# A change to a kernel

A Trainium2 kernel in Tile. Each change is traced through the code before it is run; then its result is given, and at the end why.

## The inputs

From the reference program:

~~~python
D_MODEL = 1024
BATCH = 1
SEQ = 512
DEPTH = 2
N_HEADS = 16
HEAD_DIM = 64
ATTN_WIDTH = N_HEADS * HEAD_DIM
DILATED_PATTERNS = ((128, 1), (512, 4), (2048, 16))
N_GROUPS = len(DILATED_PATTERNS)
FOX_Q_BLOCK = 128
ROT_DIM = HEAD_DIM // 4
ROPE_THETA = 500000.0
D_FF = -(-8 * D_MODEL // (3 * 256)) * 256
RMS_EPS = 1e-6
NEG_INF = -1e30
N_MIXERS = 2
N_A_LAYERS = (DEPTH + 1) // 2
N_B_LAYERS = DEPTH // 2
N_LRU = (DEPTH + 1) // 2
N_RET = DEPTH // 2
D_RNN = 3 * D_MODEL // 2
N_GATE_BLOCKS = 16
BLOCK_W = D_RNN // N_GATE_BLOCKS
CONV_W = 4
C_RG = 8.0
RET_HEADS = D_MODEL // 256
QK_HEAD = 256
V_HEAD = 2 * QK_HEAD
QK_DIM = RET_HEADS * QK_HEAD
V_DIM = RET_HEADS * V_HEAD
CHUNK = 128
ROPE_BASE = 10000.0
GN_EPS = 1e-5
_drawn_inputs = setup_inputs
def setup_inputs(seed=0):
    out = dict(first_inputs(seed))
    for name, value in second_inputs(seed + 1).items():
        if name != "x":
            out[name + "_2"] = value
    return out
def setup_inputs(seed=0):
    import zlib
    import numpy as np
    out = dict(_drawn_inputs(seed))
    spreads = {}
    factors = {'a_norm': 3.685, 'b_norm': 3.298, 'lru_b_a_2': 8.0, 'lru_b_x_2': 7.492}
    for name, (base, spread) in spreads.items():
        noise = np.random.default_rng([zlib.crc32(name.encode()), seed]).standard_normal(out[name].shape)
        drawn = base * np.exp(spread * noise) if base else spread * noise
        out[name] = __import__('jax').numpy.asarray(drawn.astype(out[name].dtype))
    for name, factor in factors.items():
        out[name] = (out[name] * factor).astype(out[name].dtype)
    return out
~~~

## The kernel

This version passes the check below.

~~~python
import math
from contextlib import ExitStack, contextmanager
import numpy as np
import concourse.bass as bass
import concourse.tile as tile
from concourse import bass_isa, mybir
from concourse._compat import with_exitstack
F32 = mybir.dt.float32
F32R = mybir.dt.float32r
AF = mybir.ActivationFunctionType
ALU = mybir.AluOpType
RED = bass_isa.ReduceOp
P = 128
S = 512
HALF = S // 2
D = 1024
KC = D // P
NPAIR = 8
NF = 22
DFF = NF * P
DRNN = 1536
NCH = DRNN // P
RMS_EPS = 1e-6
GN_EPS = 1e-5
NEG = -1e30
UNIT = 1024
_PAR = {}
_npar = 0
for _name, _n in (
    ("a_norm", 8), ("ffn0", 8), ("b_norm", 8), ("ffn1", 8), ("final", 8), ("pre0", 8),
    ("post0", 8), ("pre1", 8), ("post1", 8), ("conv_w", 48), ("conv_b", 12), ("b_a", 12),
    ("b_x", 12), ("lam", 12), ("b_f", 16),
):
    _PAR[_name] = (_npar, _n)
    _npar += _n
NPAR = _npar
_CST = {}
_ncst = 0
for _name, _n in (
    ("ident", 128), ("ones", 128), ("tri", 128), ("mask0", 384), ("mask1", 128), ("mask2", 128),
    ("foxmask", 512), ("rotc", 512), ("rots", 512), ("cos", 512), ("sin", 512), ("decay", 2048),
):
    _CST[_name] = (_ncst, _n)
    _ncst += _n
NCST = _ncst
NKEEP = 384
NUNITS = 352 + 12 + 16 + 8
PSB = {"mm": 3, "sc": 2, "pv": 2, "sm": 1}
CYCLE = ("mm", "sc", "pv", "mm", "sc", "pv", "mm")
@with_exitstack
def block_kernel(ctx: ExitStack, tc: tile.TileContext, xT, wall, par_d, cst_d, outT, rec):
    nc = tc.nc
    V, A, G, T = nc.vector, nc.scalar, nc.gpsimd, nc.tensor
    keep = ctx.enter_context(tc.tile_pool(name="keep", bufs=1))
    hp = ctx.enter_context(tc.tile_pool(name="hp", bufs=1))
    wp = ctx.enter_context(tc.tile_pool(name="wp", bufs=3))
    small = ctx.enter_context(tc.tile_pool(name="small", bufs=6))
    pp = ctx.enter_context(tc.tile_pool(name="pp", bufs=1, space=bass.MemoryType.PSUM))
    uid = [0]
    where = {}
    def nm(s):
        uid[0] += 1
        return f"{s}{uid[0]}"
    @contextmanager
    def room(name, **tags):
        with tc.tile_pool(name=name, bufs=1) as pool:
            was = {t: where.get(t) for t in tags}
            for t, n in tags.items():
                where[t] = (pool, n)
            yield
            where.update(was)
    def gen(tag, dt=F32, cols=S):
        pool, n = where[tag]
        return pool.tile([P, cols], dt, tag=tag, name=nm(tag), bufs=n)
    ctx.enter_context(room("base", x=16, t=5, c=4, n=4))
    turn = [0]
    def psum(tag="mm"):
        if tag == "any":
            turn[0] += 1
            tag = CYCLE[turn[0] % len(CYCLE)]
        return pp.tile([P, S], F32, tag=tag, name=nm("ps"), bufs=PSB[tag])
    def sm(n):
        return small.tile([P, n], F32, tag=f"sm{n}", name=nm("sm"))
    def f32(t):
        return t.bitcast(F32)
    units = {}
    wpos = [0]
    def issue(u, n=UNIT):
        if u in units or u >= NUNITS:
            return
        hi = wp.tile([P, UNIT], F32R, tag="wh", name=nm("wh"))
        lo = wp.tile([P, UNIT], F32R, tag="wl", name=nm("wl"))
        third = where.get("third") if u % 3 == 2 else None
        units[u] = (hi, lo)
        if third == "x":
            n = S
        elif not third:
            raw = wp.tile([P, UNIT], F32, tag="wr", name=nm("wr"), bufs=2)
        for c in range(0, UNIT, n):
            cs = slice(c, c + n)
            if third:
                raw = gen(third, cols=n)
            r = raw if third else raw[:, cs]
            nc.sync.dma_start(r, wall[u][:, cs])
            A.copy(hi[:, cs], r)
            V.tensor_tensor(lo[:, cs], r, f32(hi[:, cs]), ALU.subtract)
            yield
    def wget(spec, width=P):
        a = wpos[0]
        wpos[0] += width
        u, c = a // UNIT, a % UNIT
        assert c + width <= UNIT
        rec.append((a, width, spec))
        for n in range(3):
            for _ in issue(u + n):
                pass
        hi, lo = units[u]
        return hi[:, c : c + width], lo[:, c : c + width]
    def wblk(name, k, c0, width=P):
        return wget((name, k * P, c0), width)
    def mm3(o, w, x, start, stop):
        T.matmul(o, w[0], x[0], start=start, stop=False)
        T.matmul(o, w[0], x[1], start=False, stop=False)
        T.matmul(o, w[1], x[0], start=False, stop=stop)
    def proj(name, c0, xs, tag="any", o=None, tok=None):
        first = o is None
        if first:
            o = psum(tag)
        n = len(xs)
        for k in range(n):
            w = wblk(name, k, c0)
            if tok is None:
                mm3(o, w, xs[k], k == 0, k == n - 1)
            else:
                ts_ = slice(tok * HALF, (tok + 1) * HALF)
                mm3(o[:, ts_], w, [x[:, ts_] for x in xs[k]], k == 0 and first, k == n - 1 and not first)
        return o
    cst = keep.tile([P, NKEEP], F32, tag="cst", name="cst")
    par = keep.tile([P, NPAR], F32, tag="par", name="par")
    def C(name):
        o, n = _CST[name]
        return cst[:, o : o + n]
    def pcol(name, i):
        o, _ = _PAR[name]
        return par[:, o + i : o + i + 1]
    ident, ones = C("ident"), C("ones")
    h = [hp.tile([P, S], F32, tag=f"h{k}", name=f"h{k}") for k in range(KC)]
    one = keep.tile([P, 1], F32, tag="one", name="one")
    V.memset(one, 1.0)
    A.sqrt(one, one)
    first = issue(0, S)
    next(first)
    nc.sync.dma_start(par, par_d)
    for k in range(KC):
        if k == 4:
            next(first)
        nc.sync.dma_start(h[k], xT[k * P : (k + 1) * P, :])
    list(issue(1))
    def load_const(name, i=0, tag="c", cols=S, q=nc.gpsimd):
        o, _ = _CST[name]
        t = gen(tag, cols=cols)
        q.dma_start(t, cst_d[:, o + i * S : o + i * S + cols])
        return t
    nc.sync.dma_start(cst, cst_d[:, :NKEEP])
    def split(src, gcol, tag):
        hi = gen(tag, F32R)
        lo = gen(tag, F32R)
        split_to((hi, lo), src, gcol)
        return hi, lo
    made = [None]
    def last_act():
        return made[0].ins
    def split_to(parts, src, gcol, sl=slice(None)):
        hi, lo, src = parts[0][:, sl], parts[1][:, sl], src[:, sl]
        if gcol is None:
            A.copy(hi, src)
            V.tensor_tensor(lo, src, f32(hi), ALU.subtract)
        else:
            made[0] = A.activation(hi, src, AF.Copy, scale=gcol)
            V.scalar_tensor_tensor(lo, src, gcol, f32(hi), ALU.mult, ALU.subtract)
    class SumSq:
        def __init__(self, n=S, eng=G):
            self.acc, self.n, self.eng = None, n, eng
        def add(self, src, scale=None, last=False):
            sq = gen("n")[:, : self.n]
            if scale is None:
                A.activation(sq, src, AF.Square)
            else:
                A.activation(sq, src, AF.Square, scale=scale)
            if self.acc is None:
                self.acc = sq
            elif last:
                self.acc = self.acc, sq
            else:
                self.eng.tensor_tensor(self.acc, self.acc, sq, ALU.add)
    def colsums(accs, perm=False):
        o = psum("sm")
        ls, n = [], 0
        for parts in accs:
            parts = parts if isinstance(parts, tuple) else (parts,)
            for a in parts:
                m = a.shape[1] // P
                ls += [(n + t, a[:, t * P : (t + 1) * P]) for t in range(m)]
                if perm:
                    v = a.rearrange("p (l c) -> p c l", c=4)
                    ls += [(n + 4 + c, v[:, c, :]) for c in range(4)]
            n += m + (4 if perm else 0)
        for i, (t, l) in enumerate(ls):
            T.matmul(o[:, t : t + 1], l, ones[:, 0:1], start=(i == 0), stop=(i == len(ls) - 1), skip_group_check=True)
        return o[:, :n]
    def rsqrt_cols(v, n):
        s = sm(8)[:, :n]
        A.sqrt(s, v)
        r = sm(8)[:, :n]
        V.reciprocal(r, s)
        t = sm(8)[:, :n]
        V.tensor_tensor(t, r, r, ALU.mult)
        V.tensor_tensor(t, t, v, ALU.mult)
        V.tensor_scalar(t, t, -0.5, 1.5, ALU.mult, ALU.add)
        r2 = small.tile([P, 8], F32, tag="rc", name=nm("rc"))[:, :n]
        V.tensor_tensor(r2, r, t, ALU.mult)
        return r2
    def bcast(rc, rb):
        n = rb.shape[1] // P
        dg = gen("n")
        for t in range(n):
            V.tensor_scalar(dg[:, t * P : (t + 1) * P], ident, rc[:, t : t + 1], None, ALU.mult)
        o = psum("sm")
        T.matmul(o[:, : n * P], ones, dg[:, : n * P], start=True, stop=True)
        A.copy(rb, o[:, : n * P])
        return rb
    class Factor:
        def __init__(self, acc, n, eps, perm=False, rb=None, tag="c"):
            self.args = acc, n, eps, perm
            self.rb, self.tag = rb, tag
        def one(self):
            acc, n, eps, perm = self.args
            o = colsums([acc], perm)
            m = o.shape[1]
            v = sm(8)[:, :m]
            V.tensor_scalar(v, o, 1.0 / n, eps, ALU.mult, ALU.add)
            self.rc = rsqrt_cols(v, m)
            return self
        def two(self):
            if self.rb is None:
                self.rb = gen(self.tag)
            bcast(self.rc, self.rb)
            return self
    xs = []
    ss = SumSq(eng=V)
    for k in range(KC):
        xs.append(split(h[k], pcol("a_norm", k), "x"))
    with tc.issue_after(last_act()):
        for k in range(KC):
            ss.add(h[k])
    fac = Factor(ss.acc, D, RMS_EPS, perm=True)
    rotc, rots = load_const("rotc", q=nc.sync), load_const("rots", q=nc.sync)
    shuf = [8 + i for i in range(8)] + list(range(8)) + list(range(16, 32))
    def pv_(t):
        return t.rearrange("p (l c) -> p c l", c=4)
    def cv_(t):
        return t.rearrange("p (c l) -> p c l", c=4)
    def rot_evac(o, permuted):
        a, b = gen("t"), gen("t")
        V.tensor_tensor(a, o, rotc, ALU.mult)
        V.stream_shuffle(b, o, shuf)
        G.tensor_tensor(b, b, rots, ALU.mult)
        q = gen("q")
        if permuted:
            V.tensor_tensor(cv_(q), pv_(a), pv_(b), ALU.add)
        else:
            V.tensor_tensor(q, a, b, ALU.add)
        return q
    def v_tile(tag, n, ws, order, rcol):
        vt = gen(tag, cols=4 * n * 192)
        v4 = vt.rearrange("p (t q x) -> p t q x", t=4, x=192)
        for t in range(4):
            G.memset(v4[:, t, :, 64:128], 1.0)
        po = [psum(), psum()]
        for k in range(KC):
            w = wget((ws, k), 256)
            for t in range(4):
                l = [(pv_(x)[:, t, :] if order else x[:, t * P : (t + 1) * P]) for x in xs[k]]
                mm3(po[t // 2][:, (t % 2) * 256 : (t % 2 + 1) * 256], l, w, k == 0 and t % 2 == 0, k == KC - 1 and t % 2 == 1)
        for t in range(4):
            src = po[t // 2][:, (t % 2) * 256 : (t % 2 + 1) * 256].rearrange("p (q e d) -> p q e d", q=n, e=2)
            dst = v4[:, t].rearrange("p q (e d) -> p q e d", e=3)[:, :, 0:3:2, :]
            A.activation(dst, src, AF.Copy, scale=rcol(t))
        return v4
    def finish(pvps):
        rd, ov = gen("u"), gen("u")
        A.copy(rd[0:64], pvps[0][64:128])
        A.copy(rd[64:128], pvps[1][0:64])
        V.reciprocal(rd, rd)
        V.tensor_tensor(ov[0:64], pvps[0][0:64], rd[0:64], ALU.mult)
        V.tensor_tensor(ov[64:128], pvps[1][64:128], rd[64:128], ALU.mult)
        return ov
    def resid(m, o, gname, ss, xs):
        V.tensor_tensor(h[m], o, h[m], ALU.add)
        if xs is not None:
            xs.append(split(h[m], pcol(gname, m), "x"))
            ss.add(h[m])
    def out_part(name, ys, k0, k1, gname=None, ss=None, xs=None):
        for m in range(KC):
            o = psum()
            for k in range(k0, k1):
                mm3(o, wblk(name, k, m * P), ys[k], k == k0, k == k1 - 1)
            resid(m, o, gname, ss, xs)
    room1 = room("p1", o=12, q=10, v0=2, v1=2, s=2, u=5, mk=1)
    room1.__enter__()
    mk = load_const("mask0", tag="mk", cols=640, q=nc.sync)
    mask0, mask1, mask2 = mk[:, :384], mk[:, 384:512], mk[:, 512:640]
    ovT = []
    v0 = None
    W4 = (64, 64, 64, 32)
    def qk_proj(p):
        out = {}
        for g in (1, 2, 0):
            tq, tk = {1: ("mm", "mm"), 2: ("mm", "sc"), 0: ("sc", "pv")}[g] if p == 0 else ("mm", "mm")
            q = proj("a_w_in", g * 3072 + p * P, xs, tq)
            if p == 0 and g == 1:
                fac.one()
            k = proj("a_w_in", g * 3072 + 1024 + p * P, xs, tk)
            if p == 0 and g == 1:
                fac.two()
                V.tensor_tensor(rotc, rotc, fac.rb, ALU.mult)
                V.tensor_tensor(rots, rots, fac.rb, ALU.mult)
            out[g] = rot_evac(q, True), rot_evac(k, g > 0)
        return out
    def scores(qk):
        ps_ = []
        for hh in range(2):
            r = slice(64 * hh, 64 * hh + 64)
            s = gen("s", cols=1920)
            s1, s2, sa, sb = s[:, 0:512], s[:, 512:1024], s[:, 1024:1536], s[:, 1536:1920]
            for g, dst, mk in ((1, s1, mask1), (2, s2, mask2)):
                o = psum("sc")
                q, k = qk[g]
                for c in range(4):
                    cs = slice(c * P, (c + 1) * P)
                    T.matmul(o[:, cs], k[r, cs], q[r, cs], start=(c == 0), stop=(c == 3), skip_group_check=True)
                V.scalar_tensor_tensor(
                    dst.rearrange("p (c l) -> p c l", c=4), cv_(o), 0.125,
                    mk.unsqueeze(1).to_broadcast([P, 4, P]), ALU.mult, ALU.add)
            q0, k0 = qk[0]
            qv = cv_(q0)
            oa, ob = psum("sc"), psum("sc")
            for j in range(4):
                o, c0 = ((oa, 0), (oa, 256), (ob, 0), (ob, 256))[j]
                w = W4[j]
                T.matmul(o[:, c0 : c0 + 4 * w].rearrange("p (c l) -> p c l", c=4), k0[r, j * P : (j + 1) * P],
                         qv[r, :, 32 * j : 32 * j + w], start=(j % 2 == 0), stop=(j % 2 == 1), skip_group_check=True)
            V.scalar_tensor_tensor(
                sa.rearrange("p (j x) -> p j x", j=2), oa.rearrange("p (j x) -> p j x", j=2), 0.125,
                mask0[:, :256].unsqueeze(1).to_broadcast([P, 2, 256]), ALU.mult, ALU.add)
            V.scalar_tensor_tensor(sb, ob[:, :384], 0.125, mask0, ALU.mult, ALU.add)
            mx = gen("u")
            V.tensor_tensor(mx, s1, s2, ALU.max)
            mv = cv_(mx)
            sj = [s[:, 1024 + 256 * j : 1024 + 256 * j + 4 * W4[j]].rearrange("p (c l) -> p c l", c=4) for j in range(4)]
            for j in range(4):
                m_ = mv[:, :, 32 * j : 32 * j + W4[j]]
                V.tensor_tensor(m_, m_, sj[j], ALU.max)
            mb = gen("u")
            G.partition_all_reduce(mb, mx, P, RED.max)
            sv = s[:, 0:1024].rearrange("p (g x) -> p g x", g=2)
            V.tensor_tensor(sv, sv, mb.unsqueeze(1).to_broadcast([P, 2, S]), ALU.subtract)
            mbv = cv_(mb)
            for j in range(4):
                V.tensor_tensor(sj[j], sj[j], mbv[:, :, 32 * j : 32 * j + W4[j]], ALU.subtract)
            A.activation(s[:, :1920], s[:, :1920], AF.Exp)
            ps_.append((s1, s2, sj))
        return ps_
    def weigh(p, ps_, v0, v1):
        pvps = []
        for hh in range(2):
            s1, s2, sj = ps_[hh]
            vs_ = slice(64 * hh, 64 * hh + 128)
            pvp = psum("pv")
            for g, src in ((1, s1), (2, s2)):
                for c in range(4):
                    cs = slice(c * P, (c + 1) * P)
                    T.matmul(pvp[:, cs], v1[:, c, g - 1, vs_], src[:, cs], start=(g == 1 and c == 0), stop=False, skip_group_check=True)
            pvv = cv_(pvp)
            for j in range(4):
                T.matmul(pvv[:, :, 32 * j : 32 * j + W4[j]], v0[:, j, p % 2, vs_], sj[j], start=False, stop=(j == 3), skip_group_check=True)
            pvps.append(pvp)
        ov = finish(pvps)
        hi, lo = gen("o", F32R), gen("o", F32R)
        A.copy(pv_(hi), cv_(ov))
        V.tensor_tensor(pv_(lo), cv_(ov), pv_(f32(hi)), ALU.subtract)
        ovT.append((hi, lo))
    todo = None
    for p in range(NPAIR):
        qk = qk_proj(p)
        if todo:
            weigh(*todo)
        if p == 5:
            out_part("a_w_out", ovT, 0, 3)
        ps_ = scores(qk)
        v1 = v_tile("v1", 2, ("v12", p), True, lambda t: fac.rc[:, 4 + t : 5 + t])
        if p % 2 == 0:
            v0 = v_tile("v0", 2, ("v0", p), False, lambda t: fac.rc[:, t : t + 1])
        todo = p, ps_, v0, v1
    weigh(*todo)
    out_part("a_w_out", ovT, 3, 6)
    ss0, nxs = SumSq(), []
    out_part("a_w_out", ovT, 6, 8, "ffn0", ss0, nxs)
    xs = nxs
    room1.__exit__(None, None, None)
    def ffn(i, ss, xs, after):
        fac = Factor(ss.acc, D, RMS_EPS)
        with room(f"f{i}", a=28, wr3=1):
            for half in range(2):
                act = []
                for f in range(half * 11, half * 11 + 11):
                    og = proj(f"gu{i}", f * P, xs)
                    if f == 0:
                        fac.one()
                    ou = proj(f"gu{i}", DFF + f * P, xs)
                    if f == 0:
                        rb = fac.two().rb
                    gs, us = gen("t"), gen("t")
                    V.tensor_tensor(gs, og, rb, ALU.mult)
                    A.activation(gs, gs, AF.Silu)
                    V.tensor_tensor(us, ou, rb, ALU.mult)
                    V.tensor_tensor(us, us, gs, ALU.mult)
                    act.append(split(us, None, "a"))
                for m in range(KC):
                    o = psum("any")
                    for k in range(11):
                        mm3(o, wblk(f"down{i}", half * 11 + k, m * P), act[k], k == 0, k == 10)
                    V.tensor_tensor(h[m], o, h[m], ALU.add)
                    if half == 1:
                        after(m)
    ss, nxs = SumSq(), []
    def after0(m):
        nxs.append(split(h[m], pcol("b_norm", m), "x"))
        ss.add(h[m])
    ffn(0, ss0, xs, after0)
    xs = nxs
    zps = psum("sc")
    wz = wget(("z",), P)
    wpos[0] += UNIT - P
    for k in range(KC):
        cs = slice(16 * k, 16 * k + 16)
        mm3(zps[:16, :], [w[:, cs] for w in wz], xs[k], k == 0, k == KC - 1)
    qk0 = proj("b_w_in", 0, xs, "mm"), proj("b_w_in", 1024, xs, "mm")
    fac = Factor(ss.acc, D, RMS_EPS).one()
    rc = fac.rc
    z16 = gen("t")[:16]
    A.copy(z16, zps[:16])
    zt = psum("sc")
    for t in range(4):
        T.transpose(zt[:, 16 * t : 16 * t + 16], z16[:, t * P : (t + 1) * P], ident[:16, :16])
    z = sm(64)
    b_f = par[:, _PAR["b_f"][0] : _PAR["b_f"][0] + 16]
    for t in range(4):
        cs = slice(16 * t, 16 * t + 16)
        V.scalar_tensor_tensor(z[:, cs], zt[:, cs], rc[:, t : t + 1], b_f, ALU.mult, ALU.add)
    def log1p_exp_negabs(z, u, w, t):
        V.tensor_scalar(u, z, -1.0, None, ALU.mult)
        V.tensor_tensor(u, u, z, ALU.min)
        A.activation(u, u, AF.Exp)
        V.tensor_scalar(w, u, 2.0, None, ALU.add)
        V.reciprocal(t, w)
        V.tensor_tensor(w, u, t, ALU.mult)
        V.tensor_tensor(t, w, w, ALU.mult)
        V.tensor_scalar(u, t, 1.0 / 15, None, ALU.mult)
        for n in (13, 11, 9, 7, 5, 3):
            V.scalar_tensor_tensor(u, u, 1.0 / n, t, ALU.add, ALU.mult)
        V.scalar_tensor_tensor(u, u, 1.0, w, ALU.add, ALU.mult)
        V.tensor_scalar(u, u, 2.0, None, ALU.mult)
    nlf, w_, t_ = sm(64), sm(64), sm(64)
    log1p_exp_negabs(z, nlf, w_, t_)
    V.tensor_scalar(z, z, 0.0, None, ALU.min)
    V.tensor_tensor(nlf, nlf, z, ALU.subtract)
    cps = psum("sc")
    for t in range(4):
        cs = slice(16 * t, 16 * t + 16)
        for u in range(t + 1):
            T.matmul(cps[:, cs], C("tri") if u == t else ones, nlf[:, 16 * u : 16 * u + 16], start=(t == 0 and u == 0),
                     stop=(t == 3 and u == 3), skip_group_check=True)
    ncol = keep.tile([P, 64], F32, tag="ncol", name="ncol")
    V.tensor_copy(ncol, cps[:, :64])
    rb = fac.two().rb
    rb8 = gen("c")
    scaled = V.tensor_scalar(rb8, rb, 0.125, None, ALU.mult)
    with tc.issue_after(scaled.ins):
        fin = keep.tile([P, 16], F32, tag="fin", name="fin")
        gF, gF0 = fin[:, 0:8], fin[:, 8:16]
        o1, o2 = _PAR["final"][0], _PAR["pre0"][0]
        V.tensor_copy(gF, par[:, o1 : o1 + 8])
        V.tensor_tensor(gF0, par[:, o1 : o1 + 8], par[:, o2 : o2 + 8], ALU.mult)
        lo_ = _PAR["lam"][0]
        lam = par[:, lo_ : lo_ + 12]
        c8 = keep.tile([P, 12], F32, tag="c8", name="c8")
        nc8 = keep.tile([P, 12], F32, tag="nc8", name="nc8")
        w12, t12 = sm(12), sm(12)
        log1p_exp_negabs(lam, c8, w12, t12)
        V.tensor_scalar(t12, lam, -1.0, 0.0, ALU.mult, ALU.max)
        V.tensor_tensor(c8, c8, t12, ALU.add)
        V.tensor_scalar(c8, c8, 8.0, None, ALU.mult)
        V.tensor_scalar(nc8, c8, -1.0, None, ALU.mult)
    room2 = room("p2", o=16, q=5, v0=2, s=6, u=5, fm=1)
    room2.__enter__()
    foxmask = load_const("foxmask", tag="fm")
    ovT = []
    JO = (0, 512, 896, 1152, 1280)
    def fox_qk(p):
        qo, ko = qk0 if p == 0 else (proj("b_w_in", p * P, xs, "mm"), proj("b_w_in", 1024 + p * P, xs, "mm"))
        q, k = gen("q"), gen("q")
        V.tensor_tensor(q, qo, rb8, ALU.mult)
        V.tensor_tensor(k, ko, rb, ALU.mult)
        return q, k
    def fox_scores(p, q, k):
        ps_ = []
        for hh in range(2):
            r = slice(64 * hh, 64 * hh + 64)
            hd = 2 * p + hh
            s = gen("s", cols=1280)
            sj = [s[:, JO[j] : JO[j + 1]] for j in range(4)]
            for js in ((0,), (1,), (2, 3)):
                o = psum("sc")
                for j in js:
                    c0 = 256 if j == 3 else 0
                    T.matmul(o[:, c0 : c0 + S - P * j], k[r, j * P : (j + 1) * P], q[r, j * P :],
                             start=(j < 3), stop=(j != 2), skip_group_check=True)
                for j in js:
                    c0, n = (256 if j == 3 else 0), S - P * j
                    V.scalar_tensor_tensor(sj[j], o[:, c0 : c0 + n], ncol[:, 16 * j + hd : 16 * j + hd + 1], foxmask[:, :n], ALU.add, ALU.add)
            mx = gen("u")
            G.tensor_copy(mx[:, :P], sj[0][:, :P])
            V.tensor_tensor(mx[:, P:], sj[0][:, P:], sj[1], ALU.max)
            for j in (2, 3):
                V.tensor_tensor(mx[:, j * P :], mx[:, j * P :], sj[j], ALU.max)
            mb = gen("u")
            G.partition_all_reduce(mb, mx, P, RED.max)
            for j in range(4):
                V.tensor_tensor(sj[j], sj[j], mb[:, j * P :], ALU.subtract)
            A.activation(s, s, AF.Exp)
            ps_.append(sj)
        return ps_
    def fox_weigh(p, ps_, v0):
        pvps = []
        for hh in range(2):
            sj = ps_[hh]
            pvp = psum("pv")
            for j in range(4):
                T.matmul(pvp[:, j * P :], v0[:, j, p % 2, 64 * hh : 64 * hh + 128], sj[j], start=(j == 0), stop=(j == 3), skip_group_check=True)
            pvps.append(pvp)
        ovT.append(split(finish(pvps), None, "o"))
    todo = []
    for p in range(NPAIR):
        qk = fox_qk(p)
        if len(todo) == 2:
            fox_weigh(*todo.pop(0))
        ps_ = fox_scores(p, *qk)
        if p % 2 == 0:
            v0 = v_tile("v0", 2, ("vb", p), False, lambda t: rc[:, t : t + 1])
        todo.append((p, ps_, v0))
    fox_weigh(*todo[0])
    fox_weigh(*todo[1])
    out_part("b_w_out", ovT, 0, 5)
    ss1, nxs = SumSq(), []
    out_part("b_w_out", ovT, 5, 8, "ffn1", ss1, nxs)
    xs = nxs
    room2.__exit__(None, None, None)
    ss, ss2, nxs = SumSq(), SumSq(), []
    def after1(m):
        nxs.append(split(h[m], gF0[:, m : m + 1], "x"))
        ss.add(h[m])
        ss2.add(h[m], gF[:, m : m + 1])
    ffn(1, ss1, xs, after1)
    xs = nxs
    lru_o = [proj("lru_in", 0, xs)]
    co = colsums([ss.acc, ss2.acc])
    v = sm(8)
    V.tensor_scalar(v, co[:, :8], 1.0 / D, None, ALU.mult)
    v1 = sm(8)[:, :4]
    V.tensor_scalar(v1, v[:, :4], RMS_EPS, None, ALU.add)
    r1 = rsqrt_cols(v1, 4)
    v2 = sm(8)[:, :4]
    V.tensor_tensor(v2, r1, r1, ALU.mult)
    V.tensor_tensor(v2, v2, v[:, 4:8], ALU.mult)
    V.tensor_scalar(v2, v2, RMS_EPS, None, ALU.add)
    r2 = rsqrt_cols(v2, 4)
    V.tensor_tensor(r2, r2, r1, ALU.mult)
    lru_o.append(proj("lru_in", P, xs))
    r12 = bcast(r2, gen("c"))
    xb = [None] * NCH
    xsp = [None] * NCH
    hs = [None] * NCH
    def lru_x(j):
        o = lru_o[j] if j < 2 else proj("lru_in", j * P, xs)
        t = gen("t")
        V.tensor_tensor(t, o, r12, ALU.mult)
        y = gen("y")
        A.activation(y, t, AF.Identity, scale=pcol("conv_w", 36 + j), bias=pcol("conv_b", j))
        for i in (1, 2):
            V.scalar_tensor_tensor(y[:, i:], t[:, : S - i], pcol("conv_w", (3 - i) * 12 + j), y[:, i:], ALU.mult, ALU.add)
        G.tensor_scalar(t, t, pcol("conv_w", j), None, ALU.mult)
        G.tensor_tensor(y[:, 3:], t[:, : S - 3], y[:, 3:], ALU.add)
        xb[j] = y
        xsp[j] = split(y, None, "xs")
    WIN = ((0, 1), (0, 1, 2), (1, 2))
    last = [None]
    def tabled(*args, **kw):
        if last[0] is None:
            last[0] = A.activation(*args, **kw)
        else:
            with tc.issue_after(last[0].ins):
                last[0] = A.activation(*args, **kw)
    def lru_gates(q):
        rs, is_ = [], []
        for g, bias in (("wa", "b_a"), ("wx", "b_x")):
            for a in range(3):
                o = psum("any")
                for n, b in enumerate(WIN[a]):
                    mm3(o, wget((g, 3 * q + b, 3 * q + a)), xsp[3 * q + b], n == 0, n == len(WIN[a]) - 1)
                t = gen("ri")
                tabled(t, o, AF.Sigmoid, bias=pcol(bias, 3 * q + a))
                (rs if g == "wa" else is_).append(t)
        for a in range(3):
            j = 3 * q + a
            G.tensor_tensor(is_[a], is_[a], xb[j], ALU.mult)
        als, ths = [], []
        for a in range(3):
            j = 3 * q + a
            al, th = gen("ri"), gen("hs")
            tabled(al, rs[a], AF.Exp, scale=nc8[:, j : j + 1])
            tabled(th, rs[a], AF.Tanh, scale=c8[:, j : j + 1])
            a2 = rs[a]
            A.activation(a2, al, AF.Square)
            V.scalar_tensor_tensor(th, a2, 1.0, th, ALU.add, ALU.mult)
            als.append(al)
            ths.append(th)
        for a in range(3):
            tabled(ths[a], ths[a], AF.Sqrt)
        for a in range(3):
            V.tensor_tensor(ths[a], ths[a], is_[a], ALU.mult)
            V.tensor_tensor_scan(ths[a], als[a], ths[a], 0.0, ALU.mult, ALU.add)
            hs[3 * q + a] = ths[a]
    room3 = room("p3", hs=12, wr3=1)
    room3.__enter__()
    where["third"] = "wr3"
    gate = []
    def lru_gate(j, tag="t"):
        o = proj("lru_in", DRNN + j * P, xs)
        t = gen(tag)
        V.tensor_tensor(t, o, r12, ALU.mult)
        return t
    room3g = room("p3g", g=4)
    room3g.__enter__()
    with room("p3a", y=6, xs=12, ri=9):
        for q in range(5):
            if q < 4:
                for j in range(3 * q, 3 * q + 3):
                    lru_x(j)
            if q > 0:
                gate.append(lru_gate(q - 1, "g"))
            if q > 0:
                lru_gates(q - 1)
    room3b = room("p3b", ys=24)
    room3b.__enter__()
    ys = []
    r1b = bcast(r1, gen("c"))
    for j in range(NCH):
        t = gate[j] if j < len(gate) else lru_gate(j)
        if 0 < j <= KC:
            m = j - 1
            V.scalar_tensor_tensor(h[m], h[m], gF[:, m : m + 1], r1b, ALU.mult, ALU.mult)
        tabled(t, t, AF.Silu)
        G.tensor_tensor(t, t, hs[j], ALU.mult)
        ys.append(split(t, None, "ys"))
    def post_proj(name, gname, ys, tok, new, mid):
        ss = SumSq(HALF)
        ts_ = slice(tok * HALF, (tok + 1) * HALF)
        os = []
        for m in range(KC):
            if m == 2:
                mid()
            o = psum("any")
            n = len(ys)
            for k in range(n):
                mm3(o[:, :HALF], wblk(name, k, m * P), [y[:, ts_] for y in ys[k]], k == 0, k == n - 1)
            os.append(new())
            ss.add(o[:, :HALF], last=(m == KC - 1))
            A.activation(os[m], o[:, :HALF], AF.Copy, scale=pcol(gname, m))
        return os, Factor(ss.acc, D, RMS_EPS, rb=gen("n")[:, :HALF])
    xs = []
    rb, rcs = gen("c"), []
    def lru_resid(tok, os, fac):
        ts_ = slice(tok * HALF, (tok + 1) * HALF)
        rp = fac.one().two().rb
        yield
        ss = SumSq(HALF)
        for m in range(KC):
            (G if m % 2 else V).tensor_tensor(os[m], os[m], rp, ALU.mult)
            V.tensor_tensor(h[m][:, ts_], h[m][:, ts_], os[m], ALU.add)
            if tok == 0:
                xs.append((gen("x", F32R), gen("x", F32R)))
            split_to(xs[m], h[m], pcol("pre1", m), ts_)
            ss.add(h[m][:, ts_], last=(m == KC - 1))
            yield
        f = Factor(ss.acc, D, RMS_EPS, rb=rb[:, ts_]).one().two()
        rcs.extend([f.rc[:, 0:1], f.rc[:, 1:2]])
    pair = []
    def new_os():
        if not pair:
            t = gen("t")
            pair.extend((t[:, :HALF], t[:, HALF:]))
        return pair.pop(0)
    first = post_proj("lru_out", "post0", ys, 0, new_os, lambda: None)
    second = post_proj("lru_out", "post0", ys, 1, new_os, lambda: list(lru_resid(0, *first)))
    room3b.__exit__(None, None, None)
    where["third"] = None
    room3g.__exit__(None, None, None)
    room3.__exit__(None, None, None)
    cosr, sinr = load_const("cos"), load_const("sin")
    def rot_half(o1, o2):
        a, b = gen("t"), gen("t")
        V.tensor_tensor(a, o1, cosr, ALU.mult)
        V.tensor_tensor(b, o1, sinr, ALU.mult)
        c, d = gen("t"), gen("t")
        V.tensor_tensor(c, o2, sinr, ALU.mult)
        V.tensor_tensor(d, o2, cosr, ALU.mult)
        G.tensor_tensor(a, a, c, ALU.subtract)
        G.tensor_tensor(d, d, b, ALU.add)
        return split(a, None, "q"), split(d, None, "q")
    def v_part(hd, vps, ts_):
        for kk in range(KC):
            w = wblk("ret_in", kk, 2048 + hd * 512, 512)
            for t in ts_:
                l = [x[:, t * P : (t + 1) * P] for x in xs[kk]]
                mm3(vps[t], l, w, kk == 0, kk == KC - 1)
    room4 = room("p4", y1=16)
    room4.__enter__()
    room4a = room("p4a", q=11, v=9, sc=8, dec=1)
    room4a.__enter__()
    y1 = []
    vs, dec = [None] * 4, None
    def ret_v(hd, vps, ts_):
        v_part(hd, vps, ts_)
        for t in ts_:
            vs[t] = split(vps[t], rcs[t], "v")
    def ret_qk(hd):
        cq = (hd * 256, hd * 256 + P, 1024 + hd * 256, 1024 + hd * 256 + P)
        if hd > 0:
            q = rot_half(proj("ret_in", cq[0], xs, "mm"), proj("ret_in", cq[1], xs, "mm"))
            return q, rot_half(proj("ret_in", cq[2], xs, "mm"), proj("ret_in", cq[3], xs, "mm"))
        ret_v(0, [psum("pv"), psum("pv")], (0, 1))
        steps = lru_resid(1, *second)
        next(steps)
        qo = [psum(x) for x in ("mm", "mm", "mm", "sc")]
        for tok in range(2):
            sl = slice(tok * HALF, (tok + 1) * HALF)
            for i, c in enumerate(cq):
                for k in range(KC):
                    mm3(qo[i][:, sl], wblk("ret_in", k, c), [x[:, sl] for x in xs[k]], k == 0 and tok == 0, k == KC - 1 and tok == 1)
                if tok == 0:
                    next(steps), next(steps)
            for _ in steps:
                pass
        V.tensor_tensor(cosr, cosr, rb, ALU.mult)
        V.tensor_tensor(sinr, sinr, rb, ALU.mult)
        return rot_half(qo[0], qo[1]), rot_half(qo[2], qo[3])
    def ret_scores(qs, ks, dec):
        sc = []
        for j in range(4):
            n = S - P * j
            o = psum("sc")
            for c in range(2):
                mm3(o[:, :n], [x[:, j * P : (j + 1) * P] for x in ks[c]], [x[:, j * P :] for x in qs[c]], c == 0, c == 1)
            t = gen("t")
            V.tensor_tensor(t[:, :n], o[:, :n], dec[:, :n], ALU.mult)
            parts = gen("sc", F32R), gen("sc", F32R)
            split_to(parts, t, None, slice(0, n))
            sc.append([x[:, :n] for x in parts])
        return sc
    def ret_out(sc):
        os = []
        for e in range(4):
            o = psum("pv")
            for j in range(4):
                mm3(o[:, j * P :], [x[:, e * P : (e + 1) * P] for x in vs[j]], sc[j], j == 0, j == 3)
            t = gen("y1")
            A.copy(t, o)
            os.append(t)
        acc = gen("n")
        G.tensor_tensor(acc, os[0], os[1], ALU.add)
        V.tensor_tensor(acc, acc, os[2], ALU.add)
        V.tensor_tensor(acc, acc, os[3], ALU.add)
        return os, acc
    def ret_mean(os, acc):
        mo = psum("sm")
        T.matmul(mo, ones, acc, start=True, stop=True)
        ss = SumSq()
        for e in range(4):
            V.scalar_tensor_tensor(os[e], mo, -1.0 / 512, os[e], ALU.mult, ALU.add)
            ss.add(os[e])
        return Factor(ss.acc, 512, GN_EPS, tag="n")
    def ret_norm(os, f):
        gb = f.two().rb
        for e in range(4):
            V.tensor_tensor(os[e], os[e], gb, ALU.mult)
        y1.extend(os)
    sc = None
    for hd in range(5):
        if hd < 4:
            qs, ks = ret_qk(hd)
            dec = load_const("decay", hd, "dec")
        if hd > 0:
            os, acc = ret_out(sc)
        if hd < 4:
            if hd == 0:
                ret_v(0, [None, None, psum("mm"), psum("sc")], (2, 3))
            else:
                vps = [psum(x) for x in ("mm", "mm", "mm", "sc")]
                v_part(hd, vps, range(4))
                f = ret_mean(os, acc)
                for t in range(4):
                    vs[t] = split(vps[t], rcs[t], "v")
                f.one()
            sc = ret_scores(qs, ks, dec)
            if hd > 0:
                ret_norm(os, f)
    room4a.__exit__(None, None, None)
    room4b = room("p4b", ys=32)
    room4b.__enter__()
    f = None
    ys = []
    for i in range(16):
        o = proj("ret_in", 4096 + i * P, xs)
        if i == 0:
            f = ret_mean(os, acc)
        elif i == 1:
            f.one()
        elif i == 2:
            ret_norm(os, f)
        t = gen("t")
        V.tensor_tensor(t, o, rb, ALU.mult)
        A.activation(t, t, AF.Silu)
        G.tensor_tensor(t, t, y1[i], ALU.mult)
        ys.append(split(t, None, "ys"))
    def put(tok, os, fac):
        ts_ = slice(tok * HALF, (tok + 1) * HALF)
        rp = fac.one().two().rb
        with tc.manual_schedule(engines={V.engine, G.engine}):
            for m in range(KC):
                E = G if m in (2, 5) else V
                E.tensor_tensor(os[m], os[m], rp, ALU.mult)
                E.tensor_tensor(os[m], os[m], h[m][:, ts_], ALU.add)
                nc.sync.dma_start(outT[m * P : (m + 1) * P, ts_], os[m])
    new_os = lambda: gen("y1")[:, :HALF]
    where["third"] = "x"
    first = post_proj("ret_out", "post1", ys, 0, new_os, lambda: None)
    second = post_proj("ret_out", "post1", ys, 1, new_os, lambda: put(0, *first))
    put(1, *second)
    room4b.__exit__(None, None, None)
    room4.__exit__(None, None, None)
    assert (wpos[0] + UNIT - 1) // UNIT == NUNITS, wpos[0] / UNIT
def _constants():
    f = np.float32
    out = np.zeros((P, NCST), f)
    def put(name, a):
        o, n = _CST[name]
        out[:, o : o + n] = a
    put("ident", np.eye(P, dtype=f))
    put("ones", np.ones((P, P), f))
    put("tri", np.triu(np.ones((P, P), f)))
    kk = np.arange(P)[:, None]
    c, l = np.divmod(np.arange(256), 64)
    d = (4 * l + c)[None, :] - kk
    m64 = np.where((d >= 0) & (d <= 128), 0.0, NEG).astype(f)
    c, l = np.divmod(np.arange(128), 32)
    d = (4 * l + c)[None, :] - kk
    m32 = np.where((d >= 0) & (d <= 128), 0.0, NEG).astype(f)
    put("mask0", np.concatenate([m64, m32], 1))
    d = np.arange(P)[None, :] - kk
    put("mask1", np.where(d >= 0, 0.0, NEG).astype(f))
    put("mask2", np.where((d >= 0) & (d % 4 == 0), 0.0, NEG).astype(f))
    put("foxmask", np.where(np.arange(S)[None, :] - kk >= 0, 0.0, NEG).astype(f))
    pos = np.arange(S, dtype=f)
    inv = f(500000.0) ** (-np.arange(8, dtype=f) * f(2.0) / f(16))
    ang = pos[None, :] * inv[:, None].astype(f)
    rc, rs = np.ones((64, S), f), np.zeros((64, S), f)
    rc[0:8] = rc[8:16] = np.cos(ang)
    rs[0:8] = -np.sin(ang)
    rs[8:16] = np.sin(ang)
    put("rotc", np.concatenate([rc, rc]))
    put("rots", np.concatenate([rs, rs]))
    inv = f(10000.0) ** (-np.arange(0, 256, 2, dtype=f) / f(256))
    ang = pos[None, :] * inv[:, None].astype(f)
    put("cos", np.cos(ang))
    put("sin", np.sin(ang))
    d = (np.arange(S)[None, :] - kk).astype(np.float64)
    dec = []
    for hd in range(4):
        lg = np.float64(np.log(f(1.0) - f(2.0) ** f(-5.0 - hd)))
        dec.append((np.where(d >= 0, np.exp(np.maximum(d, 0) * lg), 0.0) / 16).astype(f))
    put("decay", np.concatenate(dec, 1))
    return out
def _pack_stream(rec, W):
    out = np.zeros((NUNITS, P, UNIT), np.float32)
    for a, width, spec in rec:
        u, c = divmod(a, UNIT)
        dst = out[u, :, c : c + width]
        if isinstance(spec[0], tuple):
            (kind, p), k = spec
            rows = slice(k * P, (k + 1) * P)
            if kind == "v12":
                for g in (1, 2):
                    c0 = g * 3072 + 2048 + p * P
                    dst[:, (g - 1) * P : g * P] = W["a_w_in"][rows, c0 : c0 + P]
            else:
                c0 = 2048 + p * P
                dst[:] = W["a_w_in" if kind == "v0" else "b_w_in"][rows, c0 : c0 + 256]
        elif spec[0] in ("wa", "wx"):
            w = W[spec[0]]
            r0, c0 = spec[1] * P, spec[2] * P
            for n in range(16):
                b0, b1 = 96 * n, 96 * n + 96
                ra, rb = max(b0, r0), min(b1, r0 + P)
                ca, cb = max(b0, c0), min(b1, c0 + P)
                if ra < rb and ca < cb:
                    dst[ra - r0 : rb - r0, ca - c0 : cb - c0] = w[n, ra - b0 : rb - b0, ca - b0 : cb - b0]
        elif spec[0] == "z":
            w = W["b_w_in"]
            for k in range(KC):
                dst[:, 16 * k : 16 * k + 16] = w[k * P : (k + 1) * P, 3072:3088]
        else:
            _, r0, c0 = spec
            dst[:] = W[spec[0]][r0 : r0 + P, c0 : c0 + width]
    return out
def _pack_params(i):
    out = np.zeros((P, NPAR), np.float32)
    def put(name, v):
        o, n = _PAR[name]
        out[:, o : o + n] = np.asarray(v).reshape(n, P).T
    put("a_norm", i["a_norm"][0])
    put("ffn0", i["ffn_norm"][0])
    put("b_norm", i["b_norm"][0])
    put("ffn1", i["ffn_norm"][1])
    put("final", i["final_norm"])
    put("pre0", i["norm_pre_2"][0])
    put("post0", i["norm_post_2"][0])
    put("pre1", i["norm_pre_2"][1])
    put("post1", i["norm_post_2"][1])
    put("conv_w", i["lru_conv_w_2"][0])
    put("conv_b", i["lru_conv_b_2"][0])
    put("b_a", i["lru_b_a_2"][0])
    put("b_x", i["lru_b_x_2"][0])
    put("lam", i["lru_lambda_2"][0])
    out[:, _PAR["b_f"][0] : _PAR["b_f"][0] + 16] = i["b_f"][0][None, :]
    return out
def kernel(**inputs):
    import concourse.bacc as _bacc
    from concourse.bass_utils import run_bass_kernel_spmd as _run
    i = {k: np.asarray(v) for k, v in inputs.items()}
    W = {
        "a_w_in": i["a_w_in"][0], "a_w_out": i["a_w_out"][0],
        "b_w_in": i["b_w_in"][0], "b_w_out": i["b_w_out"][0],
        "gu0": i["ffn_w_gu"][0], "gu1": i["ffn_w_gu"][1],
        "down0": i["ffn_w_down"][0], "down1": i["ffn_w_down"][1],
        "lru_in": i["lru_w_in_2"][0], "lru_out": i["lru_w_out_2"][0],
        "wa": i["lru_w_a_2"][0], "wx": i["lru_w_x_2"][0],
        "ret_in": i["ret_w_in_2"][0], "ret_out": i["ret_w_out_2"][0],
    }
    nc = _bacc.Bacc("TRN2", target_bir_lowering=False, num_devices=1)
    def din(name, shape):
        return nc.dram_tensor(name, shape, F32, kind="ExternalInput").ap()
    xT = din("in_x_dram", (D, S))
    wall = din("in_w_dram", (NUNITS, P, UNIT))
    par = din("in_par_dram", (P, NPAR))
    cst = din("in_cst_dram", (P, NCST))
    outT = nc.dram_tensor("out_0_dram", (D, S), F32, kind="ExternalOutput").ap()
    rec = []
    with tile.TileContext(nc, schedule_with_timeline_sim=True) as tc:
        block_kernel(tc, xT, wall, par, cst, outT, rec)
    arrays = {
        "in_x_dram": np.ascontiguousarray(i["x"][0].T),
        "in_w_dram": _pack_stream(rec, W),
        "in_par_dram": _pack_params(i),
        "in_cst_dram": _constants(),
    }
    r = _run(nc, [arrays], core_ids=[0])
    got = np.asarray(r.results[0]["out_0_dram"])
    return np.ascontiguousarray(got.T)[None]
~~~

## The check

Each version is built for the chip and then run in the instruction-level simulator with its race detector on. The run must end, and the outputs must be finite and agree with the reference within bounds. A version can fail by a data race, a semaphore race, a deadlock, NaN or inf, wrong values, a read of memory that it has not written, or a refusal by the build. The simulator fills memory that was never written with NaN and refuses most reads of bytes that still belong to an earlier tile. Tile gives a tile its slot at its first write; tiles of one tag take their slots in the order in which the code first writes them, while other ready work may be reordered; a deadlock over slots is found when the kernel is built.

## Change 1, to the kernel above

~~~diff
--- before.py
+++ after.py
@@ -44,6 +44,7 @@
     _ncst += _n
 NCST = _ncst
 NKEEP = 384
+POOLSUB = 1
 NUNITS = 352 + 12 + 16 + 8
 PSB = {"mm": 3, "sc": 2, "pv": 2, "sm": 1}
 CYCLE = ("mm", "sc", "pv", "mm", "sc", "pv", "mm")
@@ -162,6 +163,8 @@
         q.dma_start(t, cst_d[:, o + i * S : o + i * S + cols])
         return t
     nc.sync.dma_start(cst, cst_d[:, :NKEEP])
+    ones_r = keep.tile([P, P], F32R, tag="ones_r", name="ones_r")
+    V.tensor_copy(ones_r, ones)
     def split(src, gcol, tag):
         hi = gen(tag, F32R)
         lo = gen(tag, F32R)
@@ -222,11 +225,16 @@
         return r2
     def bcast(rc, rb):
         n = rb.shape[1] // P
-        dg = gen("n")
-        for t in range(n):
-            V.tensor_scalar(dg[:, t * P : (t + 1) * P], ident, rc[:, t : t + 1], None, ALU.mult)
+        rh = small.tile([P, 8], F32R, tag="rh", name=nm("rh"), bufs=2)
+        rl = sm(8)
+        V.tensor_copy(rh[:, :n], rc[:, :n])
+        V.tensor_tensor(rl[:, :n], rc[:, :n], f32(rh[:, :n]), ALU.subtract)
         o = psum("sm")
-        T.matmul(o[:, : n * P], ones, dg[:, : n * P], start=True, stop=True)
+        for i, r in enumerate((f32(rh), rl)):
+            dg = gen("n", F32R)[:, : n * P]
+            V.tensor_tensor(dg.rearrange("p (t x) -> p t x", t=n), ident.unsqueeze(1).to_broadcast([P, n, P]),
+                            r[:, :n].unsqueeze(2).to_broadcast([P, n, P]), ALU.mult)
+            T.matmul(o[:, : n * P], ones_r, dg, start=(i == 0), stop=(i == 1))
         A.copy(rb, o[:, : n * P])
         return rb
     class Factor:
@@ -260,12 +268,12 @@
         return t.rearrange("p (l c) -> p c l", c=4)
     def cv_(t):
         return t.rearrange("p (c l) -> p c l", c=4)
-    def rot_evac(o, permuted):
+    def rot_evac(o, permuted, tag="q"):
         a, b = gen("t"), gen("t")
         V.tensor_tensor(a, o, rotc, ALU.mult)
         V.stream_shuffle(b, o, shuf)
         G.tensor_tensor(b, b, rots, ALU.mult)
-        q = gen("q")
+        q = gen(tag)
         if permuted:
             V.tensor_tensor(cv_(q), pv_(a), pv_(b), ALU.add)
         else:
@@ -295,6 +303,18 @@
         V.tensor_tensor(ov[0:64], pvps[0][0:64], rd[0:64], ALU.mult)
         V.tensor_tensor(ov[64:128], pvps[1][64:128], rd[64:128], ALU.mult)
         return ov
+    def stack(q, k):
+        ks, qs = [gen("q", F32R) for _ in range(2)], [gen("q", F32R) for _ in range(2)]
+        for hh in range(2):
+            r, r_ = slice(64 * hh, 64 * hh + 64), slice(64 - 64 * hh, 128 - 64 * hh)
+            A.copy(ks[hh][r], k[r])
+            V.tensor_tensor(ks[hh][r_], k[r], f32(ks[hh][r]), ALU.subtract)
+            A.copy(qs[hh][r], q[r])
+            A.copy(qs[hh][r_], q[r])
+        ql, qh = gen("q", F32R), gen("t", F32R)
+        A.copy(qh, q)
+        V.tensor_tensor(ql, q, f32(qh), ALU.subtract)
+        return ks, qs, ql
     def resid(m, o, gname, ss, xs):
         V.tensor_tensor(h[m], o, h[m], ALU.add)
         if xs is not None:
@@ -306,7 +326,7 @@
             for k in range(k0, k1):
                 mm3(o, wblk(name, k, m * P), ys[k], k == k0, k == k1 - 1)
             resid(m, o, gname, ss, xs)
-    room1 = room("p1", o=12, q=10, v0=2, v1=2, s=2, u=5, mk=1)
+    room1 = room("p1", o=16, q=11, kt=1, v0=1, v1=1, s=2, u=5, mk=1)
     room1.__enter__()
     mk = load_const("mask0", tag="mk", cols=640, q=nc.sync)
     mask0, mask1, mask2 = mk[:, :384], mk[:, 384:512], mk[:, 512:640]
@@ -325,7 +345,10 @@
                 fac.two()
                 V.tensor_tensor(rotc, rotc, fac.rb, ALU.mult)
                 V.tensor_tensor(rots, rots, fac.rb, ALU.mult)
-            out[g] = rot_evac(q, True), rot_evac(k, g > 0)
+            if g > 0:
+                out[g] = rot_evac(q, True), rot_evac(k, True)
+            else:
+                out[g] = stack(rot_evac(q, True, "kt"), rot_evac(k, False, "kt"))
         return out
     def scores(qk):
         ps_ = []
@@ -342,14 +365,15 @@
                 V.scalar_tensor_tensor(
                     dst.rearrange("p (c l) -> p c l", c=4), cv_(o), 0.125,
                     mk.unsqueeze(1).to_broadcast([P, 4, P]), ALU.mult, ALU.add)
-            q0, k0 = qk[0]
-            qv = cv_(q0)
+            ks, qs, ql = qk[0]
+            qv, lv = cv_(qs[hh]), cv_(ql)
             oa, ob = psum("sc"), psum("sc")
             for j in range(4):
                 o, c0 = ((oa, 0), (oa, 256), (ob, 0), (ob, 256))[j]
                 w = W4[j]
-                T.matmul(o[:, c0 : c0 + 4 * w].rearrange("p (c l) -> p c l", c=4), k0[r, j * P : (j + 1) * P],
-                         qv[r, :, 32 * j : 32 * j + w], start=(j % 2 == 0), stop=(j % 2 == 1), skip_group_check=True)
+                o_, kj, t_ = cv_(o[:, c0 : c0 + 4 * w]), slice(j * P, (j + 1) * P), slice(32 * j, 32 * j + w)
+                T.matmul(o_, ks[hh][:, kj], qv[:, :, t_], start=(j % 2 == 0), stop=False, skip_group_check=True)
+                T.matmul(o_, ks[hh][r, kj], lv[r, :, t_], start=False, stop=(j % 2 == 1), skip_group_check=True)
             V.scalar_tensor_tensor(
                 sa.rearrange("p (j x) -> p j x", j=2), oa.rearrange("p (j x) -> p j x", j=2), 0.125,
                 mask0[:, :256].unsqueeze(1).to_broadcast([P, 2, 256]), ALU.mult, ALU.add)
@@ -395,17 +419,15 @@
         qk = qk_proj(p)
         if todo:
             weigh(*todo)
-        if p == 5:
-            out_part("a_w_out", ovT, 0, 3)
         ps_ = scores(qk)
         v1 = v_tile("v1", 2, ("v12", p), True, lambda t: fac.rc[:, 4 + t : 5 + t])
         if p % 2 == 0:
             v0 = v_tile("v0", 2, ("v0", p), False, lambda t: fac.rc[:, t : t + 1])
         todo = p, ps_, v0, v1
     weigh(*todo)
-    out_part("a_w_out", ovT, 3, 6)
     ss0, nxs = SumSq(), []
-    out_part("a_w_out", ovT, 6, 8, "ffn0", ss0, nxs)
+    out_part("a_w_out", ovT, 0, 5)
+    out_part("a_w_out", ovT, 5, 8, "ffn0", ss0, nxs)
     xs = nxs
     room1.__exit__(None, None, None)
     def ffn(i, ss, xs, after):
@@ -509,11 +531,11 @@
     JO = (0, 512, 896, 1152, 1280)
     def fox_qk(p):
         qo, ko = qk0 if p == 0 else (proj("b_w_in", p * P, xs, "mm"), proj("b_w_in", 1024 + p * P, xs, "mm"))
-        q, k = gen("q"), gen("q")
+        q, k = gen("t"), gen("t")
         V.tensor_tensor(q, qo, rb8, ALU.mult)
         V.tensor_tensor(k, ko, rb, ALU.mult)
-        return q, k
-    def fox_scores(p, q, k):
+        return stack(q, k)
+    def fox_scores(p, ks, qs, ql):
         ps_ = []
         for hh in range(2):
             r = slice(64 * hh, 64 * hh + 64)
@@ -524,8 +546,9 @@
                 o = psum("sc")
                 for j in js:
                     c0 = 256 if j == 3 else 0
-                    T.matmul(o[:, c0 : c0 + S - P * j], k[r, j * P : (j + 1) * P], q[r, j * P :],
-                             start=(j < 3), stop=(j != 2), skip_group_check=True)
+                    o_, kj = o[:, c0 : c0 + S - P * j], slice(j * P, (j + 1) * P)
+                    T.matmul(o_, ks[hh][:, kj], qs[hh][:, j * P :], start=(j < 3), stop=False, skip_group_check=True)
+                    T.matmul(o_, ks[hh][r, kj], ql[r, j * P :], start=False, stop=(j != 2), skip_group_check=True)
                 for j in js:
                     c0, n = (256 if j == 3 else 0), S - P * j
                     V.scalar_tensor_tensor(sj[j], o[:, c0 : c0 + n], ncol[:, 16 * j + hd : 16 * j + hd + 1], foxmask[:, :n], ALU.add, ALU.add)
@@ -537,7 +560,7 @@
             mb = gen("u")
             G.partition_all_reduce(mb, mx, P, RED.max)
             for j in range(4):
-                V.tensor_tensor(sj[j], sj[j], mb[:, j * P :], ALU.subtract)
+                (G if j < POOLSUB else V).tensor_tensor(sj[j], sj[j], mb[:, j * P :], ALU.subtract)
             A.activation(s, s, AF.Exp)
             ps_.append(sj)
         return ps_
@@ -847,11 +870,13 @@
         ts_ = slice(tok * HALF, (tok + 1) * HALF)
         rp = fac.one().two().rb
         with tc.manual_schedule(engines={V.engine, G.engine}):
-            for m in range(KC):
-                E = G if m in (2, 5) else V
-                E.tensor_tensor(os[m], os[m], rp, ALU.mult)
-                E.tensor_tensor(os[m], os[m], h[m][:, ts_], ALU.add)
-                nc.sync.dma_start(outT[m * P : (m + 1) * P, ts_], os[m])
+            for E, ms in ((V, (0, 1, 2, 3, 4)), (G, (5, 6, 7))):
+                for m, m1 in zip((None,) + ms, ms + (None,)):
+                    if m1 is not None:
+                        E.tensor_tensor(os[m1], os[m1], rp, ALU.mult)
+                    if m is not None:
+                        E.tensor_tensor(os[m], os[m], h[m][:, ts_], ALU.add)
+                        nc.sync.dma_start(outT[m * P : (m + 1) * P, ts_], os[m])
     new_os = lambda: gen("y1")[:, :HALF]
     where["third"] = "x"
     first = post_proj("ret_out", "post1", ys, 0, new_os, lambda: None)
~~~

### Trace

1. The diff in order.
- `POOLSUB = 1` is a constant used once, in `fox_scores`.
- `ones_r` is a keep tile of [128,128] F32R, copied from `ones` on Vector after the `cst` DMA.
- `bcast` now splits `rc` into `rh` (new small tag, 2 slots) and `rl` (tag `sm8`). It makes two `dg` tiles of tag `n` and accumulates two matmuls in one `sm` bank.
- `rot_evac` takes a tag for its result.
- `stack` is new: five tiles of tag `q` and one of tag `t`.
- `room1` changes to `o=16, q=11, kt=1, v0=1, v1=1`.
- `qk_proj` group 0 goes through `stack`, with its inputs in tag `kt`. `scores` issues two matmuls per block.
- The `out_part` calls change from 0-3/3-6/6-8 to 0-5/5-8, both after the pair loop.
- `fox_qk` and `fox_scores` use `stack`, and one subtract moves to GpSimd.
- `put` reorders Vector and GpSimd work.

2. `ones_r`. The write `V.tensor_copy(ones_r, ones)` reads `cst`, whose DMA `nc.sync.dma_start(cst, cst_d[:, :NKEEP])` stands two lines above. `ones` lies at columns 128-255, inside the 384. The value 1.0 survives rounding to F32R. The name is bound before the first call of `bcast`. Closed.

3. `bcast` operands. `dg` has n*128 columns. `ident` repeats over t, and `r[:, :n].unsqueeze(2)` repeats over x, so block t is ident times column t. `rh` holds the rounded `rc`, and `rl = rc - rh` is small. The matmul pair has start on i=0 and stop on i=1, over the same columns of one bank. Both operands are F32R. With n=2, `dg` is cut to 256 columns and the rearrange with t=2 matches. Right in value.

4. Slots of tag `n` (4). Could the second `dg` starve? The tightest place is `post_proj` tok 1 at m=2, where `mid` runs `lru_resid(0)`. The live tiles are the second pass's accumulator, its m=1 square and the two squares of the first factor: 4. `colsums` frees the first factor's two, and the m=1 square frees on its add. Then the accumulator, two `dg` and `rb` make 4. After that come the accumulator, `rb`, a new accumulator and a square: 4 again. It fits, and each release depends only on earlier lines.

5. Space. Room 1 before, in 2048-byte tiles for `o` and `q` and 6144-byte tiles for `v0` and `v1`: 12 + 10 tiles plus 4 v tiles = 45056 + 24576 = 69632. After: 16 + 11 + 1 = 28 tiles = 57344, plus 2*6144 = 12288, giving 69632. This is unchanged. The largest room is p2: 21 tiles (43008) + v0 12288 + s 30720 + u 10240 + fm 2048 = 98304. The base room is 29*2048 = 59392, h 16384, wp 32768. Keep with `ones_r` is 1536+736+32+256+64+64+64+512 = 3264. Small with `rh` is 192+192+1536+384+64 = 2368. The sum is 212480. The Trainium skill's SBUF page gives about 208 KiB usable, 212992. It fits by a few hundred bytes; p4 with p4b also has 48 tiles, 98304, and gives the same total.

6. `stack` arithmetic and operands. For hh=0, rows 0-63 of `ks[0]` hold the rounded k, rows 64-127 hold k minus that, and both halves of `qs[0]` hold the rounded q. The K=128 product is (kh+kl)·qh. The second matmul uses `ks[hh][r]` with `ql[r]`, adding kh·ql. The two inputs of `V.tensor_tensor(ks[hh][r_], k[r], f32(ks[hh][r]), ...)` start in the same quadrant, so the two-quadrant hazard does not arise. For hh=1 the row ranges swap, and all starts are 64 or 0. Every row of `ks` and `qs` is written. Legal and right.

7. `kt=1` and the order of first writes. The call is `stack(rot_evac(q, True, "kt"), rot_evac(k, False, "kt"))`. Python runs the q evacuation first: kt tile #1 is written by `V.tensor_tensor(cv_(q), ...)`. Then the k evacuation writes kt tile #2. Both are `bufs=1`, so #2 gets the slot only after the last reader of #1. Who reads #1?
- `A.copy(qs[hh][r], q[r])` and `A.copy(qs[hh][r_], q[r])` for hh = 0, 1.
- `A.copy(qh, q)` and `V.tensor_tensor(ql, q, f32(qh), ...)`.

None of these reads k, so could they run before kt #2 is written? Their destinations decide it.

8. Destinations. `qs[0]`, `qs[1]` and `ql` share tag `q` with `ks[0]` and `ks[1]`. In `stack` the first written line is `A.copy(ks[hh][r], k[r])` with hh=0, so the first writes of tag `q` run ks[0], qs[0], ks[1], qs[1], ql. Tiles of one tag are first written in that order, so qs[0] cannot be first written before ks[0]. ks[0] reads kt #2.

The chain is: ks[0] waits for kt #2 to be written; kt #2 waits for kt #1 to be released; kt #1 waits for the reads that fill qs[0], qs[1] and ql; qs[0] waits behind ks[0]. It closes on itself.

9. Could spare `q` slots break it? In pair 0, groups 1 and 2 take 4 of 11 and `stack` 5, so 9 are in use and two are free. Free slots do not change the order within the tag. Could the order of evaluation be otherwise? Both `rot_evac` results exist before `stack` is entered, and #1 is the q result in both readings. Every later `stack` in room 1 has the same shape, but pair 0 already stops.

10. The fox use of `stack`. Here q and k are of tag `t` with 5 slots: q, k, then `qh`, three at once, so both inputs coexist. Tag `q` has 5 slots, and one `stack` takes 5. The next pair's stack waits for the score matmuls of the previous pair, which come earlier in the code. No cycle here.

11. The remaining places.
- `v1=1`: v1 of pair p is written after `weigh` of p-1, which stands above it in the loop. `v0=1`: the even pair's write follows the odd pair's `weigh`. Both are ordered.
- `o=16`: 8 pairs give 16 tiles, all held until the two `out_part` calls. This fits exactly.
- `wpos` still consumes the same blocks of `a_w_out`, and `rec` records the new order.
- PSUM groups: start on the first matmul into `oa` and `ob` (j=0, 2), stop on the last. In fox the j=3 block has start False after j=2 opened the bank, on disjoint columns. Sound.
- The GpSimd subtract touches SBUF only.
- `put` does each m's multiply before its add, and each DMA follows its add.

12. Forecast. The one fault is certain on every schedule: two live `kt` tiles in one slot, with the reads that would free the first queued in tag `q` behind a tile that needs the second. It is met when slots are allotted, so the build should stop on a deadlock at pair 0, group 0. No operand refusal, space overrun or wrong value was found ahead of it.

Verdict before the run: it deadlocks (chance of passing: 5 in 100).

### Result

The version deadlocked.

~~~text
DeadlockException: Deadlock detected!
Tile v1194_1132 (needed by I-1133, InstMemset from kernel.py::286) is waiting for a slot of tag 'v1' of pool 'p1' (bufs=1); all of that tag's slots are held by v1108_535.
Tile v0280_1729 (needed by I-1730, InstMemset from kernel.py::286) is waiting for a slot of tag 'v0' of pool 'p1' (bufs=1); all of that tag's slots are held by v0117_654.
Tile kt87_439 (needed by I-440, InstTensorTensor from kernel.py::280) is waiting for a slot of tag 'kt' of pool 'p1' (bufs=1); all of that tag's slots are held by kt84_432.
Tile t137_842 (needed by I-844, InstTensorTensor from kernel.py::273) is waiting for a slot of tag 't' of pool 'base' (bufs=5); all of that tag's slots are held by t134_835, t135_836, t85_434, t86_435, t93_454.
Tile ps154_925 (needed by I-932, InstMatmult from kernel.py::123) is waiting for a slot of tag 'mm' of pool 'pp' (bufs=3); all of that tag's slots are held by ps130_804, ps140_849, ps144_880.
Tile wh159_957 (needed by I-961, InstTensorCopy from kernel.py::106) is waiting for a slot of tag 'wh' of pool 'wp' (bufs=3); all of that tag's slots are held by wh141_850, wh145_881, wh155_926.
Tile wr202_1195 (needed by I-1196, InstDMACopy from kernel.py::105) is waiting for a slot of tag 'wr' of pool 'wp' (bufs=2); all of that tag's slots are held by wr161_959, wr199_1141.
If the tiles on a line above must be live at the same time, raise bufs= for their tag or give some of them another tag.
  line 1004, in kernel: with tile.TileContext(nc, schedule_with_timeline_sim=True) as tc:
~~~

## Trying a fix

Steps 7 and 8 found this fault: `kt87_439`, the k result, waits at `I-440` for the only `kt` slot, which `kt84_432`, the q result, holds. The `t`, `v0`, `v1` and PSUM lines fit the work queued behind it. A second `kt` slot is needed, paid for with the eleventh `q` slot.

~~~diff
--- before.py
+++ after.py
@@ -327,5 +327,5 @@
                 mm3(o, wblk(name, k, m * P), ys[k], k == k0, k == k1 - 1)
             resid(m, o, gname, ss, xs)
-    room1 = room("p1", o=16, q=11, kt=1, v0=1, v1=1, s=2, u=5, mk=1)
+    room1 = room("p1", o=16, q=10, kt=2, v0=1, v1=1, s=2, u=5, mk=1)
     room1.__enter__()
     mk = load_const("mask0", tag="mk", cols=640, q=nc.sync)
~~~

With two `kt` slots both evacuations are written before `stack` reads them, so `ks[0]` can open the run of `q` tiles. One pair needs 4 + 5 = 9 `q` tiles, and 10 remain. Room p1 stays at 97792 bytes; keeping `q=11` would give 99840, or over 1,000 bytes above what the trace's budget leaves. The main risk is a fault hidden behind the deadlock, in the split matmuls, the new `bcast` or the tight space total. Chance of passing: 86 in 100.

The patched version passed the check.

The pass confirms the slot cycle and shows no second fault behind it; POOLSUB and the tight space total build and run in the simulator too, though the patched version was not run on a chip. The patch cures the fault for the check. It gives up the eleventh `q` slot, one tile of possible overlap between pairs, and keeps the rest of the change. No other printed place needs mending: the fox `stack` takes its inputs from `t`, with five slots.

## Why change 1 failed

The rule that decides the case comes from the check's text: tiles of one tag are first written in code order. Spare slots of that tag do not lift it, so a read that would free an input can wait behind a tile that needs the other input.

Before the change group 0 put both rotated results in tag `q`, with 10 slots, and had no `stack`; the score matmuls read them directly, so neither result waited for the other's slot.

On a chip. The build stops while the instructions are being ordered, so no program exists and nothing reaches a chip.

The trace in hindsight. Steps 7 and 8 decided it, and they hold.

Step 11's reading of `put`, "each m's multiply before its add, and each DMA follows its add", holds. Step 5's sums recount to 212480 of about 208 KiB, and the patched version leaves room p1 at the same size. Step 4's count of `n` tiles is not contradicted.

The pass of the patched version settles in the simulator what the deadlock had left open: `ones_r`, the two-matmul `bcast`, `v0=1`, `v1=1`, `o=16`, the fox `stack`, the GpSimd subtract under `POOLSUB` and the new `put` order all stand in it.

To carry over. When a helper takes more tiles of one tag than the tag has slots, check whether a read that must free an earlier one writes into another tag behind a tile that needs a later one; if so, give the tag a slot for each tile that must be live, or change the order of those first writes.
